# Two-layer differential attention, convolution and gated feed-forward model in fp32

A Trainium2 kernel in Tile, and a series of changes to it. Each change is traced through the code, then its result is given.

The kernel keeps activations transposed, with 1024 features as eight row blocks of 128 partitions and 1040 tokens along the free dimension. Each fp32 operand of the projections and feed-forward products is split into a rounded high part and a remainder in `F32R`, and `mm3` adds three matmuls per block into a PSUM bank. For each of two layers it runs attention head by head, with projections and gated convolution inputs woven in by Python generators, then adds the output projections into the eight `acc` rows and runs the feed-forward part as the seven products named in `PRODS`. Tiles rotate through tagged slots, among them 15 of tag `S`, 5 of tag `T` and the eight PSUM banks of `pj`, `sc` and `tr`. The framework derives the semaphores from the reads and writes of each tile, so the order in which the Python code emits the instructions fixes which value a read sees.

## The inputs

The reference program's inputs, by name, type and shape:

~~~text
x: float32 [1, 1024, 1024]
meta_tokens: float32 [16, 1024]
norm1_g: float32 [2, 1024]
w_in: float32 [2, 1024, 2560]
b_glu: float32 [2, 1024]
conv_w: float32 [2, 31, 512]
conv_b: float32 [2, 512]
conv_ln_g: float32 [2, 512]
conv_ln_b: float32 [2, 512]
lam_q1: float32 [2, 64]
lam_k1: float32 [2, 64]
lam_q2: float32 [2, 64]
lam_k2: float32 [2, 64]
subln_g: float32 [2, 128]
w_out: float32 [2, 1024, 1024]
norm2_g: float32 [2, 1024]
w_gate_up: float32 [2, 1024, 5632]
w_down: float32 [2, 2816, 1024]
final_g: float32 [1024]
~~~

## The kernel

This version passes the check below.

~~~python
import math
from contextlib import ExitStack
from itertools import chain
import numpy as np
import concourse.bass as bass
import concourse.tile as tile
from concourse import mybir
F32 = mybir.dt.float32
F32R = mybir.dt.float32r
BF16 = mybir.dt.bfloat16
AF = mybir.ActivationFunctionType
ALU = mybir.AluOpType
AX = mybir.AxisListType
P = 128
META = 16
L = 1040
D = 1024
KD = D // P
DEPTH = 2
NH = 4
HD = 64
CCH = 512
CW = 31
DFF = 2816
NF = DFF // P
EPS = 1e-5
GROUPS = ((3, 3, 3, 3, 3, 3, 4), (3, 3, 3, 3, 3, 3, 4))
NQ = 9
KCH = ((0, 400), (400, 912), (912, 1040))
CH0 = ((0, 272), (272, 656), (656, 1040))
CH1 = ((16, 528), (528, 1040))
HALVES = ((0, 528), (528, 1040))
CHF = ((16, 528), (528, 784), (784, 1040))
CHL = ((0, 352), (352, 696), (696, 1040))
SW = 1056
WB = 16
TW = 520
LA = 2
PRODS = ("a11", "s3", "s2", "s1", "a12", "a22", "s4")
OCN = (0, 4, 1, 5, 2, 6, 3, 7)
RA = 2.0
DVEJ = (0, 1)
BGSTEP = 2300.0
AHEAD = 1
CB = 2
SB = 15
PS_BUFS = {"pj": 3, "sc": 3, "tr": 2}
TB = 5
S8 = 8
NS = L // S8
PC = {}
def _cols():
    c = 0
    for l in range(DEPTH):
        for name, n in (("g1", 8), ("g2", 8), ("bglu", 8), ("cb", 4), ("lg", 4), ("lb", 4),
                        ("sub", 1), ("cw", 4 * CW)):
            PC[name, l] = c
            c += n
    PC["fg"] = c
    return c + 8
NPAR = _cols()
def key_chunks(n):
    m = -(-n // 512)
    b = [2 * (j * n // (2 * m)) for j in range(m)] + [n]
    return list(zip(b, b[1:]))
def tok(i):
    return (0, META) if i == 0 else (META + P * (i - 1), META + P * i)
def build(tc, xT, w_in, w_out, w_gu, w_down, params, lams, ctab, consts, tabs, outT):
    nc = tc.nc
    V, S, G, T_ = nc.vector, nc.scalar, nc.gpsimd, nc.tensor
    ctx = ExitStack()
    pool = lambda name, bufs, **kw: ctx.enter_context(tc.tile_pool(name=name, bufs=bufs, **kw))
    cp = pool("cp", 1)
    hp = pool("hp", 1)
    wp = pool("wp", 2)
    sp = pool("sp", 1)
    tp = pool("tp", 1)
    dp = pool("dp", 1, space=bass.MemoryType.DRAM)
    pp = pool("pp", 4, space=bass.MemoryType.PSUM)
    uid = [0]
    def nm(s):
        uid[0] += 1
        return f"{s}{uid[0]}"
    def big(dt=F32):
        return sp.tile([P, SW], dt, tag="S", name=nm("S"), bufs=SB)
    def pair(dt=F32):
        return sp.tile([P, 2, L], dt, tag="ST", name=nm("ST"), bufs=2)
    def ptile():
        return sp.tile([P, L + 4], F32, tag="p", name=nm("p"), bufs=4)
    def accs():
        a, b = pair(), pair()
        return [a[:, 0], a[:, 1], b[:, 0], b[:, 1]] + [ptile()[:, :L] for _ in range(4)]
    def tmp(dt=F32):
        return tp.tile([P, TW], dt, tag="T", name=nm("T"), bufs=TB)
    def slot(dt=F32):
        return wp.tile([P, 4 * P], dt, tag="w", name=nm("w"), bufs=WB)
    phase = []
    def open_phase(name):
        phase.append(ExitStack())
        phase.append(phase[0].enter_context(tc.tile_pool(name=name, bufs=1, reuse_waits="tile")))
    def close_phase():
        phase.pop()
        phase.pop().close()
    def small(n=NQ):
        return tp.tile([P, 16], F32, tag="small", name=nm("s"), bufs=16)
    def ps(tag):
        return pp.tile([P, 512], F32, tag=tag, name=nm(tag), bufs=PS_BUFS[tag])
    par = cp.tile([P, NPAR], F32, name="par")
    con = cp.tile([P, 2 * P + 16], F32, name="con")
    ones = cp.tile([P, P], F32, name="ones")
    onem = cp.tile([P, P], F32, name="onem")
    hh = [hp.tile([P, L], F32R, name=f"hh{k}") for k in range(KD)]
    hl = [hp.tile([P, L], F32R, name=f"hl{k}") for k in range(KD)]
    V.memset(ones, 1.0)
    V.memset(onem, 1.0 / CCH)
    def accum_sq(sqacc, first, src, c0, c1):
        if first:
            S.activation(sqacc[:, c0:c1], src, AF.Square)
        else:
            q = tmp()
            S.activation(q[:, :c1 - c0], src, AF.Square)
            V.tensor_tensor(sqacc[:, c0:c1], sqacc[:, c0:c1], q[:, :c1 - c0], op=ALU.add)
    ident = con[:, 0:P]
    mask = con[:, P:2 * P]
    m16 = con[:, 2 * P:2 * P + 16]
    nc.sync.dma_start(par, params)
    def col(name, l, i=0, n=1):
        c = PC[name, l] if l is not None else PC[name]
        return par[:, c + i:c + i + n]
    def rsqrt_cols(sq, n, blocks=range(NQ)):
        i0, i1 = blocks[0], blocks[-1] + 1
        pst = ps("sc")
        ms = small()
        V.memset(ms, 1.0)
        for i in blocks:
            a, b = tok(i)
            T_.matmul(pst[:b - a, i:i + 1], lhsT=sq[:, a:b], rhs=ones[:, 0:1], start=True, stop=True)
        f0 = max(i0, 1)
        V.tensor_scalar(ms[:, f0:i1], pst[:, f0:i1], 1.0 / n, EPS, op0=ALU.mult, op1=ALU.add)
        if i0 == 0:
            V.tensor_scalar(ms[:META, 0:1], pst[:META, 0:1], 1.0 / n, EPS, op0=ALU.mult, op1=ALU.add)
        rc = small()
        G.tensor_tensor(rc[:, i0:i1], ms[:, i0:i1], mhalf[:, i0:i1], op=ALU.pow)
        return rc
    def spread(rc, blocks=range(NQ), out=None):
        r = big() if out is None else out
        for k0, k1 in KCH:
            bl = [i for i in blocks if k0 <= tok(i)[0] < k1]
            if not bl:
                continue
            pb = ps("sc")
            dg = tmp()
            for i in bl:
                a, b = tok(i)
                n_ = b - a
                V.tensor_scalar(dg[:n_, a - k0:b - k0], ident[:n_, :n_], rc[:n_, i:i + 1], None, op0=ALU.mult)
                T_.matmul(pb[:, a - k0:b - k0], lhsT=ones[:n_, :], rhs=dg[:n_, a - k0:b - k0],
                          start=True, stop=True)
            lo, hi = tok(bl[0])[0], tok(bl[-1])[1]
            S.activation(r[:, lo:hi], pb[:, lo - k0:hi - k0], AF.Copy)
        return r
    mhalf = cp.tile([P, 16], F32, name="mhalf")
    S.activation(mhalf, ones[:, :16], AF.Copy, scale=-0.5)
    def wsplit(src, kn, scale=None, where=None):
        w = []
        for b0 in range(0, kn, 4):
            b1 = min(kn, b0 + 4)
            n = (b1 - b0) * P
            raw = slot()
            rw = raw[:, :n]
            nc.sync.dma_start(rw, src[:, b0:b1, :].rearrange("p k n -> p (k n)"))
            if where is None:
                hi, lo = slot(F32R)[:, :n], slot(F32R)[:, :n]
            else:
                hi, lo = where[:, b0 * P:b1 * P], where[:, (kn + b0) * P:(kn + b1) * P]
            if scale is None:
                S.activation(hi, rw, AF.Copy)
                V.tensor_tensor(lo, rw, hi.bitcast(F32), op=ALU.subtract)
            else:
                S.activation(hi, rw, AF.Copy, scale=scale)
                V.scalar_tensor_tensor(lo, rw, scale, hi.bitcast(F32), op0=ALU.mult, op1=ALU.subtract)
            w += [(hi[:, k * P:(k + 1) * P], lo[:, k * P:(k + 1) * P]) for k in range(b1 - b0)]
        return w
    plan, made = [], {}
    def make_plan(sub_ts):
        for l in range(DEPTH):
            for b in range(20):
                plan.append((("in", l, b), (w_in[l, b], KD), False))
            for n in range(KD):
                plan.append((("oa", l, n), (w_out[l, n, :, 0:4, :], 4, sub_ts[l]), False))
            for n in OCN:
                plan.append((("oc", l, n), (w_out[l, n, :, 4:8, :], 4), False))
            f0 = 0
            for gi, gn in enumerate(GROUPS[l]):
                for n in range(KD):
                    end = l == DEPTH - 1 and gi == len(GROUPS[l]) - 1
                    plan.append((("dn", l, gi, n), (w_down[l, n, :, f0:f0 + gn, :], gn), end and n >= 4))
                f0 += gn
    made_n = [0]
    def make(i):
        while made_n[0] <= i:
            k, args, own = plan[made_n[0]]
            made[k] = wsplit(*args, where=big(F32R) if own else None)
            made_n[0] += 1
    def fetch(*key):
        i = [p[0] for p in plan].index(key)
        make(i)
        j = i + AHEAD
        if j < len(plan) and not (plan[j][0][0] == "dn" and plan[j][0][3] == 0):
            make(j)
        return made.pop(key)
    def prefetch(*key):
        make([p[0] for p in plan].index(key))
    def mm3(out, w, xs, c0, c1):
        n = len(xs)
        for q, (wi, xi) in enumerate(((0, 0), (0, 1), (1, 0))):
            for k in range(n):
                T_.matmul(out, lhsT=w[k][wi], rhs=xs[k][xi][:, c0:c1],
                          start=(q == 0 and k == 0), stop=(q == 2 and k == n - 1))
    def mm3_some(out, w, xs, c0, c1, ks, first, last):
        for k in ks:
            for q, (wi, xi) in enumerate(((0, 0), (0, 1), (1, 0))):
                T_.matmul(out, lhsT=w[k][wi], rhs=xs[k][xi][:, c0:c1],
                          start=(first and q == 0 and k == ks[0]), stop=(last and q == 2 and k == ks[-1]))
    hs = list(zip(hh, hl))
    def split(hi, lo, src):
        S.activation(hi, src, AF.Copy)
        V.tensor_tensor(lo, src, hi.bitcast(F32), op=ALU.subtract)
    def gsplit(hi, lo, src, g):
        S.activation(hi, src, AF.Copy, scale=g)
        V.scalar_tensor_tensor(lo, src, g, hi.bitcast(F32), op0=ALU.mult, op1=ALU.subtract)
    def tt(o, a, b, op):
        V.tensor_tensor(o, a, b, op=op)
    bg, credit = [], [0.0]
    def tick(c):
        credit[0] += c
        while credit[0] >= BGSTEP:
            credit[0] -= BGSTEP
            if bg:
                bg.pop(0)()
    def flush():
        while bg:
            bg.pop(0)()
    def weave(main, filler, ratio):
        tm = tf = 0.0
        for c in main:
            tm += c
            tick(c)
            while tf < tm * ratio:
                x = next(filler, None)
                if x is None:
                    break
                tick(x)
                tf += x
    def drain(*gens):
        for g in gens:
            for c in g:
                tick(c)
    def drain_n(g, n):
        for _ in range(n):
            tick(next(g, 0.0))
    pads, turns = [], [0, 0]
    def make_pads():
        pads[:] = [[phase[1].tile([P, P], F32, tag=f"pad{i}{j}", name=nm("pad")) for j in range(2)]
                   for i in range(2)]
        for t in pads[0] + pads[1]:
            G.memset(t, 0.0)
    def padded(which):
        turns[which] += 1
        return pads[which][turns[which] % 2]
    def project_qk(l, h, cosr, sinr, st, pre=None):
        if pre is None:
            wa = fetch("in", l, 3 * h)
            wb = fetch("in", l, 3 * h + 1)
        else:
            done = []
            for c0, c1 in CH0:
                done.append((ps("pj"), ps("tr")))
            lag = 2
            steps = [(i, k + lag * i) for i in range(2) for k in range(KD)]
            for i, k in sorted(steps, key=lambda t: (t[1], t[0])):
                k -= lag * i
                for q, (x, y) in enumerate(((0, 0), (0, 1), (1, 0))):
                    if True:
                        for c, (c0, c1) in enumerate(CH0):
                            T_.matmul(done[c][i][:, :c1 - c0], lhsT=pre[i][k][x],
                                      rhs=hs[k][y][:, c0:c1], start=(k == 0 and q == 0),
                                      stop=(k == KD - 1 and q == 2))
        st += [pair(F32R) for _ in range(2)]
        if pre is not None:
            ab = [big(), big()]
            for c, (c0, c1) in enumerate(CH0):
                for i in range(2):
                    S.activation(ab[i][:, c0:c1], done[c][i][:, :c1 - c0], AF.Copy)
        for c, (c0, c1) in enumerate(CH0):
            n = c1 - c0
            if pre is None:
                pa, pb = ps("pj"), ps("pj" if h else "tr")
                mm3(pa[:, :n], wa, hs, c0, c1)
            else:
                pa, pb = ab[0][:, c0:c1], ab[1][:, c0:c1]
            t = [tmp() for _ in range(4)]
            tt(t[0][:, :n], pa[:, :n], cosr[:, c0:c1], ALU.mult)
            tt(t[1][:, :n], pa[:, :n], sinr[:, c0:c1], ALU.mult)
            yield 10 * n
            if pre is None:
                mm3(pb[:, :n], wb, hs, c0, c1)
            tt(t[2][:, :n], pb[:, :n], sinr[:, c0:c1], ALU.mult)
            tt(t[3][:, :n], pb[:, :n], cosr[:, c0:c1], ALU.mult)
            tt(t[0][:, :n], t[0][:, :n], t[2][:, :n], ALU.subtract)
            tt(t[1][:, :n], t[1][:, :n], t[3][:, :n], ALU.add)
            for x in range(2):
                split(st[0][:, x, c0:c1], st[1][:, x, c0:c1], t[x][:, :n])
            yield 10 * n
    def make_stacks(st):
        stacks = []
        for c in range(2):
            q = slice(32 * c, 32 * c + 32)
            k = slice(64 + 32 * c, 96 + 32 * c)
            three = []
            for parts in (((0, q), (1, q)), ((0, k), (0, k)), ((1, k), (1, k))):
                s = big(F32R)
                for j, (x, rows) in enumerate(parts):
                    nc.sync.dma_start(s[64 * j:64 * j + 64, :L].bitcast(F32), st[x][rows].bitcast(F32))
                three.append(s)
            stacks.append(three)
        return stacks
    def project_v(l, h, rcol, out):
        wv = fetch("in", l, 3 * h + 2)
        v0 = padded(0)
        vv = big()
        out += [v0, vv]
        def turn(vT, c0, c1):
            s0 = max(c0, META)
            if c0 == 0:
                px = ps("tr")
                T_.transpose(px[:META, :P], vT[:, 0:META], ident)
                S.activation(v0[:META, :], px[:META, :P], AF.Copy, scale=rcol[:META, 0:1])
            px = ps("tr")
            for a in range(s0, c1, P):
                T_.transpose(px[:, a - s0:a - s0 + P], vT[:, a - c0:a - c0 + P], ident)
            for a in range(s0, c1, P):
                i = 1 + (a - META) // P
                S.activation(vv[:, a - META:a - META + P], px[:, a - s0:a - s0 + P], AF.Copy,
                             scale=rcol[:, i:i + 1])
        prev = None
        for c0, c1 in CH0:
            pv = ps("pj")
            mm3(pv[:, :c1 - c0], wv, hs, c0, c1)
            vT = tmp()
            S.activation(vT[:, :c1 - c0], pv[:, :c1 - c0], AF.Copy)
            if prev:
                turn(*prev)
            prev = (vT, c0, c1)
            yield 10 * (c1 - c0) + 300
        turn(*prev)
    def attention(l, h, stacks, v0, vv, nlam, cats, fin):
        q0 = 1 if l == DEPTH - 1 else 0
        oall = big()
        o0 = phase[1].tile([META, P], F32, tag="o0", name=nm("o0"), bufs=2)
        ss = small()
        zz = [small(), small()]
        V.memset(ss, 1.0)
        V.memset(zz[0], 1.0)
        def scores(i):
            qa, qb = tok(i)
            sz = qb - qa
            p = []
            for c in range(2):
                qs, kk, kl = stacks[c]
                pt = ptile()
                nch = 0
                for k0, k1 in key_chunks(qb):
                    n = k1 - k0
                    pc = ps("sc")
                    T_.matmul(pc[:sz, :n], lhsT=qs[:, qa:qb], rhs=kk[:, k0:k1], start=True, stop=False)
                    T_.matmul(pc[:sz, :n], lhsT=qs[:, qa:qb], rhs=kl[:, k0:k1], start=False, stop=True)
                    e = min(k1, qa)
                    if e > k0:
                        V.tensor_scalar(pt[:sz, k0:e], pc[:sz, :e - k0], 1.0, None, op0=ALU.mult, op1=ALU.max,
                                        accum_out=pt[:sz, qb + nch:qb + nch + 1])
                        nch += 1
                V.tensor_tensor(pt[:sz, qa:qb], pc[:sz, qa - k0:n], mask[:sz, :sz], op=ALU.add)
                nmx = small()
                V.tensor_reduce(nmx[:sz, 0:1], pt[:sz, qa:qb + nch], op=ALU.max, axis=AX.X, negate=True)
                S.activation(pt[:sz, :qb], pt[:sz, :qb], AF.Exp, bias=nmx[:sz, 0:1], accum_out=zz[c][:sz, i:i + 1])
                p.append(pt)
            z = small()
            V.reciprocal(z[:sz, 0:1], zz[1][:sz, i:i + 1])
            V.tensor_scalar(z[:sz, 4:5], z[:sz, 0:1], zz[0][:sz, i:i + 1], nlam[:sz], op0=ALU.mult, op1=ALU.mult)
            V.scalar_tensor_tensor(p[0][:sz, :qb], p[1][:sz, :qb], z[:sz, 4:5], p[0][:sz, :qb],
                                   op0=ALU.mult, op1=ALU.add)
            return p[0]
        def turn(i, a):
            qa, qb = tok(i)
            sz = qb - qa
            blocks = []
            gs = [(1, min(4, i + 1))] + [(g, min(g + 4, i + 1)) for g in range(4, i + 1, 4)]
            for g, ge in gs:
                ptg = ps("tr")
                if g == 1:
                    T_.transpose(ptg[:META, 384:384 + sz], a[:sz, 0:META], ident[:sz, :sz])
                    aT0 = padded(1)
                    S.activation(aT0[:META, :sz], ptg[:META, 384:384 + sz], AF.Copy)
                    blocks.append((aT0[:, :sz], v0))
                    if ge <= g:
                        continue
                aT = phase[1].tile([P, 512], F32, tag="aT", name=nm("aT"), bufs=3)
                for j in range(g, ge):
                    ka, kb = tok(j)
                    T_.transpose(ptg[:, (j - g) * P:(j - g + 1) * P], a[:sz, ka:kb], ident[:sz, :sz])
                S.activation(aT[:, :(ge - g) * P], ptg[:, :(ge - g) * P], AF.Copy)
                for j in range(g, ge):
                    blocks.append((aT[:, (j - g) * P:(j - g + 1) * P], vv[:, (j - 1) * P:j * P]))
            return blocks
        def values(i, blocks):
            qa, qb = tok(i)
            sz = qb - qa
            po = ps("tr")
            for j, (lh, rh) in enumerate(blocks):
                T_.matmul(po[:sz, :P], lhsT=lh, rhs=rh, start=(j == 0), stop=(j == len(blocks) - 1))
            dst = o0[:, :] if i == 0 else oall[:, (i - 1) * P:i * P]
            S.activation(dst, po[:sz, :P], AF.Copy)
            S.activation(po[:sz, :P], po[:sz, :P], AF.Square, accum_out=ss[:sz, i:i + 1])
        prev = None
        for i in range(q0, NQ):
            if prev is not None:
                blocks = turn(*prev)
                yield 107 * prev[0] + 107
            a = scores(i)
            yield 4 * tok(i)[1] / 2.4 + 100
            if prev is not None:
                values(prev[0], blocks)
                yield 220 * prev[0] + 220
            prev = (i, a)
        blocks = turn(*prev)
        yield 107 * NQ
        values(prev[0], blocks)
        yield 220 * NQ
        fin.append((q0, ss, zz[0], o0, oall, cats))
    def finalize(q0, ss, z0, o0, oall, cats):
        r0 = small()
        V.reciprocal(r0[:, :NQ], z0[:, :NQ])
        cat = big()
        cats.append(cat)
        f = small()
        tt(f[:, :NQ], r0[:, :NQ], r0[:, :NQ], ALU.mult)
        tt(f[:, :NQ], f[:, :NQ], ss[:, :NQ], ALU.mult)
        V.tensor_scalar(f[:, :NQ], f[:, :NQ], 1.0 / P, EPS, op0=ALU.mult, op1=ALU.add)
        f2 = small()
        G.tensor_tensor(f2[:, :NQ], f[:, :NQ], mhalf[:, :NQ], op=ALU.pow)
        tt(f2[:, :NQ], f2[:, :NQ], r0[:, :NQ], ALU.mult)
        for k0, k1 in KCH:
            pc = ps("tr")
            s0 = k0
            for i in range(q0, NQ):
                a, b = tok(i)
                if a < k0 or a >= k1:
                    continue
                n = b - a
                if i == q0:
                    s0 = a
                src = o0[:, :] if i == 0 else oall[:, (i - 1) * P:i * P]
                V.tensor_scalar(src, src, f2[:n, i:i + 1], None, op0=ALU.mult)
                T_.transpose(pc[:, a - k0:b - k0], src, ident[:n, :n])
            S.activation(cat[:, s0:k1], pc[:, s0 - k0:k1 - k0], AF.Copy)
    def glu(l, j, rs, out):
        z = big()
        ct = None
        if j not in DVEJ:
            ct = phase[1].tile([P, 320], F32, tag="ct", name=nm("ct"), bufs=2)
            nc.sync.dma_start(ct, ctab[l, j])
        out.append((z, ct))
        if j in DVEJ:
            ph = lambda c0, c1: z[:, c0:c1].rearrange("p (n s) -> p n s", s=S8)
        else:
            ph = lambda c0, c1: z[:, :L].rearrange("p (s n) -> p n s", s=S8)[:, c0 // S8:c1 // S8, :]
        ns = lambda t, n: t[:, :n].rearrange("p (n s) -> p n s", s=S8)
        w = fetch("in", l, 12 + 2 * j)
        for c0, c1 in CH0:
            n = c1 - c0
            pa = ps("pj")
            mm3(pa[:, :n], w, hs, c0, c1)
            tt(ph(c0, c1), ns(pa, n), ns(rs[:, c0:c1], n), ALU.mult)
            yield 10 * n
        w = fetch("in", l, 13 + 2 * j)
        for c0, c1 in CH0:
            n = c1 - c0
            pg = ps("pj")
            mm3(pg[:, :n], w, hs, c0, c1)
            t = tmp()
            tt(t[:, :n], pg[:, :n], rs[:, c0:c1], ALU.mult)
            S.activation(t[:, :n], t[:, :n], AF.Sigmoid, bias=col("bglu", l, 4 + j))
            V.scalar_tensor_tensor(ph(c0, c1), ph(c0, c1), col("bglu", l, j), ns(t, n),
                                   op0=ALU.add, op1=ALU.mult)
            yield 10 * n
    def conv_dve(l, j, z, out):
        y = big()
        cw = lambda o: col("cw", l, (CW - 1 - o) * 4 + j)
        bg.append(lambda: V.tensor_scalar(y[:, :L], z[:, :L], cw(0), col("cb", l, j), op0=ALU.mult, op1=ALU.add))
        for o in range(1, CW):
            bg.append(lambda o=o: V.scalar_tensor_tensor(y[:, o:L], z[:, :L - o], cw(o), y[:, o:L],
                                                         op0=ALU.mult, op1=ALU.add))
        bg.append(lambda: S.activation(z[:, :L].rearrange("p (s n) -> p n s", s=S8),
                                       y[:, :L].rearrange("p (n s) -> p n s", s=S8), AF.Copy))
        out[j] = z
    def conv(l, j, z, ct, out):
        xf = big()
        xv = xf.rearrange("p (g n) -> p g n", g=8)
        V.memset(xv[:, :, 0:2], 0.0)
        for g in range(8):
            nc.sync.dma_start(xv[:, g, 2:2 + NS],
                              z[16 * g:16 * g + 16, :L].rearrange("c (s n) -> c s n", s=S8))
        y = big()
        out[j] = y
        py = None
        for g in range(8):
            w = phase[1].tile([P, 5 * P], F32, tag="cw", name=nm("cw"), bufs=CB)
            wv = w[:, :].rearrange("p (d c r) -> p d c r", d=5, c=16)
            a = ct[:, 40 * g:40 * g + 40].rearrange("p (d r) -> p d r", d=5)
            (G if l == 0 and j == 1 else V).tensor_tensor(wv, a.unsqueeze(2).broadcast_to([P, 5, 16, S8]),
                            m16.unsqueeze(1).unsqueeze(3).broadcast_to([P, 5, 16, S8]), op=ALU.mult)
            if g % 3 == 0:
                py = ps("sc")
            o = (g % 3) * NS
            for d in range(5):
                a = 0 if d <= 2 else 2
                T_.matmul(py[:, o + a:o + NS], lhsT=w[:, d * P:(d + 1) * P],
                          rhs=xv[:, g, 2 + a - d:2 + NS - d], start=(d == 0), stop=(d == 4))
            yield 1085
            if g % 3 == 2 or g == 7:
                g0 = g - g % 3
                ysb = tmp()
                S.activation(ysb[:, :o + NS], py[:, :o + NS], AF.Copy)
                for gg in range(g0, g + 1):
                    nc.sync.dma_start(y[16 * gg:16 * gg + 16, :L].rearrange("c (r n) -> c r n", r=S8),
                                      ysb[:, (gg - g0) * NS:(gg - g0 + 1) * NS])
        S.activation(y[:, :L], y[:, :L], AF.Identity, bias=col("cb", l, j))
        yield 0
    def conv_norm(l, ys, cats):
        sq = big()
        for c0, c1 in CHL:
            n = c1 - c0
            pm = ps("sc")
            for j in range(4):
                T_.matmul(pm[:, :n], lhsT=onem, rhs=ys[j][:, c0:c1], start=(j == 0), stop=(j == 3))
            for j in range(4):
                tt(ys[j][:, c0:c1], ys[j][:, c0:c1], pm[:, :n], ALU.subtract)
                accum_sq(sq, j == 0, ys[j][:, c0:c1], c0, c1)
            yield 2400
        rc = rsqrt_cols(sq, CCH)
        yield 3000
        r = spread(rc)
        yield 1500
        for j in range(4):
            tt(ys[j][:, :L], ys[j][:, :L], r[:, :L], ALU.mult)
            c = big()
            S.activation(c[:, :L].rearrange("p (n s) -> p s n", s=S8),
                         ys[j][:, :L].rearrange("p (s n) -> p s n", s=S8), AF.Silu,
                         scale=col("lg", l, j), bias=col("lb", l, j))
            ys[j] = c
            yield 2000
        for j in range(4):
            hi, lo = big(F32R), big(F32R)
            split(hi[:, :L], lo[:, :L], ys[j][:, :L])
            cats.append((hi, lo))
        yield 0
    nlams, subs = [], []
    def small_params(l):
        lam_init = 0.8 - 0.6 * math.exp(-0.3 * l)
        lt = tmp()
        nc.sync.dma_start(lt[:, :4 * HD], lams[l])
        lq = lt[:, :4 * HD].rearrange("p (a b d) -> p a b d", a=2, b=2)
        le = small()
        tt(lq[:, :, 0, :], lq[:, :, 0, :], lq[:, :, 1, :], ALU.mult)
        V.tensor_reduce(le[:, 0:2], lq[:, :, 0, :], op=ALU.add, axis=AX.X)
        S.activation(le[:, 2:4], le[:, 0:2], AF.Exp)
        nlam_t = nlams[l]
        V.scalar_tensor_tensor(nlam_t, le[:, 3:4], -lam_init, le[:, 2:3], op0=ALU.add, op1=ALU.subtract)
        sub_t = subs[l]
        V.tensor_scalar(sub_t, col("sub", l), 1.0 - lam_init, None, op0=ALU.mult)
    xraw = big()
    nc.sync.dma_start(xraw[:, :L], xT[0])
    for l in range(DEPTH):
        nlams.append(cp.tile([P, 1], F32, name=nm("nlam")))
        subs.append(cp.tile([P, 1], F32, name=nm("subs")))
    make_plan(subs)
    for l in range(DEPTH):
        open_phase(f"mix{l}")
        make_pads()
        last = l == DEPTH - 1
        chunks = CH1 if last else CH0
        if l == 0:
            hsrc = [xT[n] for n in range(KD)]
            hsave = [dp.tile([P, L], F32, name=f"hs{n}") for n in range(KD)]
        else:
            hsrc = hsave
        pre = None
        if l == 0:
            raws = []
            pre = []
            sqacc = big()
            for k in range(KD):
                if k in (0, 2):
                    pre.append(fetch("in", 0, k // 2))
                raw = big() if k else xraw
                raws.append(raw)
                if k:
                    nc.sync.dma_start(raw[:, :L], xT[k])
                gsplit(hh[k], hl[k], raw[:, :L], col("g1", 0, k))
                for c0, c1 in HALVES:
                    t = raw[:, c0:c1]
                    S.activation(sqacc[:, c0:c1] if k == 0 else t, t, AF.Square)
                    if k:
                        tt(sqacc[:, c0:c1], sqacc[:, c0:c1], t, ALU.add)
            nc.sync.dma_start(con, consts)
        rcol = rsqrt_cols(sqacc, D)
        rs = spread(rcol)
        cosr, sinr = big(), big()
        for t, i in ((cosr, 0), (sinr, 1)):
            nc.sync.dma_start(t[:, :L], tabs[i])
        for c0, c1 in CH0:
            for t in (cosr, sinr):
                tt(t[:, c0:c1], t[:, c0:c1], rs[:, c0:c1], ALU.mult)
        acats, ccats, ys, zs = [], [], [None] * 4, []
        def wout_attn(n):
            w = fetch("oa", l, n)
            t = acc[n]
            for c0, c1 in chunks:
                po = ps("pj")
                mm3(po[:, :c1 - c0], w, acats, c0, c1)
                tt(t[:, c0:c1], po[:, :c1 - c0], t[:, c0:c1], ALU.add)
                yield 5 * (c1 - c0)
        def glus(js):
            for j in js:
                yield from glu(l, j, rs, zs)
                if j in DVEJ:
                    conv_dve(l, j, zs[j][0], ys)
        st, vs = [], []
        drain(project_qk(l, 0, cosr, sinr, st, pre))
        if l == 0:
            for i in range(DEPTH):
                small_params(i)
        cats, fin = [], []
        for h in range(NH):
            stacks = make_stacks(st)
            vs = []
            drain(project_v(l, h, rcol, vs))
            if fin:
                finalize(*fin.pop())
            st = []
            if h + 2 == NH:
                fill, ratio = chain(project_qk(l, h + 1, cosr, sinr, st), glus((0,))), RA
            elif h + 1 < NH:
                fill, ratio = project_qk(l, h + 1, cosr, sinr, st), 1.3
            else:
                fill, ratio = glus((1, 2)), 1.8
            weave(attention(l, h, stacks, *vs, nlams[l], cats, fin), fill, ratio)
            drain(fill)
        fill = glus((3,))
        drain_n(fill, 2)
        finalize(*fin.pop())
        weave(conv(l, 2, *zs[2], ys), fill, 2.4)
        drain(fill)
        for cat in cats:
            hi, lo = big(F32R), big(F32R)
            a = chunks[0][0]
            split(hi[:, a:L], lo[:, a:L], cat[:, a:L])
            acats.append((hi, lo))
        acc = accs()
        for n in range(KD):
            nc.sync.dma_start(acc[n][:, chunks[0][0]:], hsrc[n][:, chunks[0][0]:])
        fill = chain(wout_attn(0), wout_attn(1))
        weave(conv(l, 3, *zs[3], ys), fill, 1.6)
        drain(fill)
        flush()
        fill = chain(*[wout_attn(n) for n in range(2, KD)])
        weave(conv_norm(l, ys, ccats), fill, 1.0)
        drain(fill)
        t0 = chunks[0][0]
        H = (L - t0) // 2
        half = ((t0, t0 + H), (t0 + H, L))
        sub = ((0, H),) if H <= 512 else ((0, H // 2), (H // 2, H))
        sqacc = big()
        homes = hh + hl
        xc = {q: [None] * 4 for q in PRODS}
        def forms(k):
            (a0, a1), (b0, b1) = half
            x, y = acc[k], acc[k + 4]
            g, e = col("g2", l, k), col("g2", l, k + 4)
            stt = lambda o, a, sc, b, op: V.scalar_tensor_tensor(o, a, sc, b, op0=ALU.mult, op1=op)
            s1, s2, s3, s4, d = [tmp()[:, :H] for _ in range(5)]
            src = {"a11": (x[:, a0:a1], g), "a12": (y[:, a0:a1], e), "s1": (d, g), "s2": (s2, None),
                   "s3": (s3, None), "a22": (s1, None), "s4": (s4, None)}
            def hi(q):
                t = homes.pop(0) if homes else big(F32R)
                xc[q][k] = (t[:, 0:H], t[:, TW:TW + H])
                a, sc = src[q]
                S.activation(xc[q][k][0], a, AF.Copy, **({} if sc is None else {"scale": sc}))
            def lo(q):
                h, t = xc[q][k]
                a, sc = src[q]
                if sc is None:
                    tt(t, a, h.bitcast(F32), ALU.subtract)
                else:
                    stt(t, a, sc, h.bitcast(F32), ALU.subtract)
            S.activation(s4, y[:, b0:b1], AF.Copy, scale=e)
            hi("a11")
            tt(d, x[:, b0:b1], x[:, a0:a1], ALU.subtract)
            stt(s3, x[:, b0:b1], g, s4, ALU.subtract)
            lo("a11")
            hi("s3")
            yield
            stt(s2, d, g, s4, ALU.subtract)
            hi("s1")
            hi("s2")
            stt(s1, y[:, a0:a1], e, s2, ALU.add)
            lo("s3")
            yield
            hi("a12")
            hi("a22")
            lo("s2")
            lo("s1")
            yield
            hi("s4")
            lo("a12")
            lo("a22")
            lo("s4")
            yield
        def squares(n):
            for c0, c1 in half:
                accum_sq(sqacc, n == 0, acc[n][:, c0:c1], c0, c1)
            yield
        raws, made7 = {}, {}
        def load7(j):
            raws[j] = []
            for t, h in ((0, 0), (1, 0), (1, 1), (0, 1)):
                r = slot()
                nc.sync.dma_start(r, w_gu[l, j, t, :, 4 * h:4 * h + 4, :].rearrange("p k n -> p (k n)"))
                raws[j].append(r)
        def hilo(j, q, src):
            hi, lo = slot(F32R), slot(F32R)
            split(hi, lo, src)
            made7[j, q] = (hi, lo)
        def prep(j, q):
            if j not in raws:
                load7(j)
            r = raws[j]
            g1, u1, u2, g2 = r[:4]
            if q == "a11":
                hilo(j, q, g1)
            elif q == "s3":
                x = slot()
                tt(x, u1, g1, ALU.subtract)
                hilo(j, q, x)
            elif q == "s2":
                x, y = slot(), slot()
                tt(x, u1, u2, ALU.add)
                tt(y, g1, x, ALU.subtract)
                r += [x, y]
                hilo(j, q, y)
            elif q == "a12":
                hilo(j, q, g2)
            elif q == "s1":
                hilo(j, q, r[4])
            elif q == "a22":
                hilo(j, q, u2)
            else:
                x = slot()
                tt(x, g2, r[5], ALU.add)
                hilo(j, q, x)
                del raws[j]
        steps = [(j, q) for j in range(NF) for q in PRODS]
        nprep = [0]
        def ahead(i):
            while nprep[0] < min(len(steps), i + 1):
                j, q = steps[nprep[0]]
                prep(j, q)
                if q == "s1" and j + 1 < NF:
                    load7(j + 1)
                nprep[0] += 1
        def product(outs, j, q, first):
            w = made7.pop((j, q))
            for c, (s0, s1) in enumerate(sub):
                for p, (wi, xi) in enumerate(((0, 0), (0, 1), (1, 0))):
                    for k in range(4):
                        T_.matmul(outs[c][:, :s1 - s0], lhsT=w[wi][:, k * P:(k + 1) * P],
                                  rhs=xc[q][k][xi][:, s0:s1], start=(first and p == 0 and k == 0),
                                  stop=(p == 2 and k == 3), skip_group_check=True)
        todo = []
        def some(n):
            while n and todo:
                if next(todo[0], 0) == 0:
                    todo.pop(0)
                else:
                    n -= 1
        no = 0
        for i, n in enumerate(OCN):
            w = fetch("oc", l, n)
            t = acc[n]
            for c0, c1 in chunks:
                po = ps(("pj", "tr")[no % 2])
                no += 1
                mm3(po[:, :c1 - c0], w, ccats, c0, c1)
                tt(t[:, c0:c1], po[:, :c1 - c0], t[:, c0:c1], ALU.add)
                some(1)
            if i % 2:
                todo.append(forms(n - 4))
                if i < 5:
                    todo += [squares(n - 4), squares(n)]
        ahead(1)
        some(99)
        todo += [squares(n) for n in OCN[4:]]
        close_phase()
        open_phase(f"ffn{l}")
        sb = [ps("sc") for _ in sub]
        for c, (s0, s1) in enumerate(sub):
            T_.matmul(sb[c][:, :s1 - s0], lhsT=xc["a11"][0][0][:, :P], rhs=xc["a11"][0][0][:, s0:s1],
                      start=True, stop=True)
        jobs, later, sq = [], [], [None]
        nd = [0]
        def down(gi, f0, gn, mids):
            end = gi == len(GROUPS[l]) - 1
            ws = {}
            if end:
                sq[0] = big()
            if end and last:
                order = [(n, [c]) for c in CHF for n in range(KD)]
                rf = big()
            else:
                order = [(n, chunks) for n in range(KD)]
            def settle(n, c0, c1, po):
                t = acc[n]
                tt(t[:, c0:c1], po[:, :c1 - c0], t[:, c0:c1], ALU.add)
                if end:
                    if not last:
                        gsplit(hh[n][:, c0:c1], hl[n][:, c0:c1], t[:, c0:c1], col("g1", l + 1, n))
                    accum_sq(sq[0], n == 0, t[:, c0:c1], c0, c1)
            outs = [(n, c) for n, cs in order for c in cs]
            owed = []
            def close(c):
                c0, c1 = c
                bl = range(1 + (c0 - META) // P, 1 + (c1 - META) // P)
                spread(rsqrt_cols(sq[0], D, bl), bl, rf)
                for m in range(KD):
                    t = acc[m]
                    V.scalar_tensor_tensor(t[:, c0:c1], t[:, c0:c1], col("fg", None, m), rf[:, c0:c1],
                                           op0=ALU.mult, op1=ALU.mult)
                    nc.sync.dma_start(outT[m, :, c0 - META:c1 - META], t[:, c0:c1])
            early = 4 if end else 0
            pos = []
            for n, (c0, c1) in outs[:early]:
                if n not in ws:
                    ws[n] = fetch("dn", l, gi, n)
                po = ps(("pj", "tr")[len(pos) % 2])
                pos.append(po)
                mm3_some(po[:, :c1 - c0], ws[n], mids, c0, c1, range(gn - 1), True, False)
            for (n, (c0, c1)), po in zip(outs, pos):
                mm3_some(po[:, :c1 - c0], ws[n], mids, c0, c1, [gn - 1], False, True)
                settle(n, c0, c1, po)
            for i, (n, (c0, c1)) in enumerate(outs):
                if i >= early:
                    if n not in ws:
                        ws[n] = fetch("dn", l, gi, n)
                    po = ps(("pj", "sc")[nd[0] % 2])
                    nd[0] += 1
                    mm3(po[:, :c1 - c0], ws[n], mids, c0, c1)
                    settle(n, c0, c1, po)
                if end and not last and c1 == L:
                    nc.sync.dma_start(hsave[n], acc[n])
                if end and last:
                    if owed and n == 2:
                        close(owed.pop())
                    if n == KD - 1:
                        owed.append((c0, c1))
            for c in owed:
                close(c)
        f0 = gi = 0
        mids = []
        i = 0
        for j in range(NF):
            gn = GROUPS[l][gi]
            m = len(mids)
            mh, ml = (big(F32R), big(F32R)) if m == 0 else (None, None) if m == 3 else [
                phase[1].tile([P, L], F32R, tag="m", name=nm("m"), bufs=4) for _ in range(2)]
            for q in PRODS:
                ahead(i + LA)
                if q == "a11":
                    sa = [ps("pj") for _ in sub]
                    product(sa, j, q, True)
                    for c, (s0, s1) in enumerate(sub):
                        S.activation(sb[c][:, :s1 - s0], sa[c][:, :s1 - s0], AF.Copy)
                elif q == "s3":
                    sd = [ps("tr") for _ in sub]
                    product(sd, j, q, True)
                    v1 = tmp()
                    for c, (s0, s1) in enumerate(sub):
                        S.activation(v1[:, s0:s1], sd[c][:, :s1 - s0], AF.Copy)
                elif q == "s2":
                    product(sb, j, q, False)
                    v0 = tmp()
                    for c, (s0, s1) in enumerate(sub):
                        S.activation(v0[:, s0:s1], sb[c][:, :s1 - s0], AF.Copy)
                elif q == "a12":
                    product(sa, j, q, False)
                    z0 = tmp()[:, :H]
                    for c, (s0, s1) in enumerate(sub):
                        tt(z0[:, s0:s1], sa[c][:, :s1 - s0], rs[:, half[0][0] + s0:half[0][0] + s1], ALU.mult)
                    S.activation(z0, z0, AF.Silu)
                elif q == "s1":
                    product(sb, j, q, False)
                    for c, (s0, s1) in enumerate(sub):
                        tt(v1[:, s0:s1], sb[c][:, :s1 - s0], v1[:, s0:s1], ALU.add)
                elif q == "a22":
                    product(sd, j, q, False)
                    tt(z0, z0, rs[:, half[0][0]:half[0][1]], ALU.mult)
                    for c, (s0, s1) in enumerate(sub):
                        tt(v0[:, s0:s1], sd[c][:, :s1 - s0], v0[:, s0:s1], ALU.add)
                    tt(z0, z0, v0[:, :H], ALU.mult)
                else:
                    product(sb, j, q, False)
                    z1 = tmp()[:, :H]
                    for c, (s0, s1) in enumerate(sub):
                        tt(z1[:, s0:s1], sb[c][:, :s1 - s0], rs[:, half[1][0] + s0:half[1][0] + s1], ALU.mult)
                    S.activation(z1, z1, AF.Silu)
                    if m == 3:
                        mh, ml = big(F32R), big(F32R)
                    split(mh[:, half[0][0]:half[0][1]], ml[:, half[0][0]:half[0][1]], z0)
                if q == "a11":
                    for f in later:
                        f()
                    later.clear()
                    if jobs:
                        prefetch("dn", l, jobs[0][0], 0)
                if j == 0:
                    some(2)
                    bl = range(1 if last else 0, NQ)
                    if q == "s2":
                        some(99)
                        rc = rsqrt_cols(sqacc, D, bl)
                    if q == "s1":
                        rs = spread(rc, bl)
                if j == NF - 1 and q == "s1":
                    prefetch("dn", l, len(GROUPS[l]) - 1, 0)
                if q == "s3":
                    for job in jobs:
                        down(*job)
                    jobs.clear()
                i += 1
            def finish(z1=z1, v1=v1, mh=mh, ml=ml):
                h0, h1 = half[1]
                tt(z1, z1, rs[:, h0:h1], ALU.mult)
                tt(z1, z1, v1[:, :H], ALU.mult)
                split(mh[:, h0:h1], ml[:, h0:h1], z1)
            later.append(finish)
            mids.append((mh, ml))
            if len(mids) == gn:
                jobs.append((gi, f0, gn, mids))
                f0 += gn
                gi += 1
                mids = []
        for f in later:
            f()
        for job in jobs:
            down(*job)
        sqacc = sq[0]
        close_phase()
    ctx.close()
def _layout(i):
    f = np.float32
    c = np.ascontiguousarray
    a = {k: np.asarray(v) for k, v in i.items()}
    x = np.concatenate([a["meta_tokens"], a["x"][0]], axis=0)
    out = {"xT": c(x.T.reshape(KD, P, L))}
    blk = lambda w: w.reshape(w.shape[0], -1, P, w.shape[2])
    wi = a["w_in"]
    cols = []
    for h in range(NH):
        for half in range(2):
            for base in (0, 512):
                for cc in range(2):
                    s = base + (h * 2 + cc) * HD + 32 * half
                    cols.append(np.arange(s, s + 32))
        cols.append(np.arange(1024 + h * P, 1024 + (h + 1) * P))
    for j in range(4):
        cols.append(np.arange(1536 + j * P, 1536 + (j + 1) * P))
        cols.append(np.arange(2048 + j * P, 2048 + (j + 1) * P))
    wi = wi[:, :, np.concatenate(cols)]
    nb = lambda w: c(blk(w).reshape(DEPTH, -1, P, w.shape[2] // P, P).transpose(0, 3, 2, 1, 4))
    out["w_in"] = nb(wi)
    out["w_out"] = nb(a["w_out"])
    gu = nb(a["w_gate_up"])
    out["w_gu"] = c(gu.reshape(DEPTH, 2, NF, P, KD, P).transpose(0, 2, 1, 3, 4, 5))
    out["w_down"] = nb(a["w_down"])
    par = np.zeros((P, NPAR), f)
    put = lambda name, l, v: par.__setitem__((slice(None), slice(PC[name, l], PC[name, l] + v.shape[1])), v)
    pk = lambda v: v.reshape(-1, P).T
    lams = []
    for l in range(DEPTH):
        put("g1", l, pk(a["norm1_g"][l]))
        put("g2", l, pk(a["norm2_g"][l]))
        put("bglu", l, pk(a["b_glu"][l]))
        put("cb", l, pk(a["conv_b"][l]))
        put("lg", l, pk(a["conv_ln_g"][l]))
        put("lb", l, pk(a["conv_ln_b"][l]))
        put("sub", l, pk(a["subln_g"][l]))
        put("cw", l, pk(a["conv_w"][l].reshape(-1)))
        lam = np.concatenate([a["lam_q1"][l], a["lam_k1"][l], a["lam_q2"][l], a["lam_k2"][l]])
        lams.append(np.broadcast_to(lam, (P, 4 * HD)))
    par[:, PC["fg"]:PC["fg"] + 8] = pk(a["final_g"])
    out["params"] = par
    out["lams"] = c(np.stack(lams))
    ct = np.zeros((DEPTH, 4, 16, S8, 8, 5, S8), f)
    cw = a["conv_w"].reshape(DEPTH, CW, 4, 8, 16)
    for s in range(S8):
        for d in range(5):
            for r in range(S8):
                off = S8 * d + r - s
                if 0 <= off < CW:
                    ct[:, :, :, s, :, d, r] = cw[:, CW - 1 - off].transpose(0, 1, 3, 2)
    out["ctab"] = ct.reshape(DEPTH, 4, P, 320)
    con = np.zeros((P, 2 * P + 16), f)
    con[:, :P] = np.eye(P, dtype=f)
    con[:, P:2 * P] = np.where(np.arange(P)[None, :] <= np.arange(P)[:, None], 0.0, -1e30)
    con[np.arange(P), 2 * P + np.arange(P) // S8] = 1.0
    out["consts"] = con
    pos = np.arange(L, dtype=f)
    inv = (10000.0 ** (-np.arange(0, HD, 2, dtype=f) / f(HD))).astype(f)
    ang = (pos[None, :] * inv[:, None]).astype(f)
    tab = np.stack([np.cos(ang.astype(np.float64)), np.sin(ang.astype(np.float64))])
    tab = np.tile(tab, (1, 4, 1))
    tab[:, :64] *= HD ** -0.5
    out["tabs"] = tab.astype(f)
    return out
_ORDER = ("xT", "w_in", "w_out", "w_gu", "w_down", "params", "lams", "ctab", "consts", "tabs")
def kernel(**inputs):
    import concourse.bacc as _bacc
    from concourse.bass_utils import run_bass_kernel_spmd as _run
    lay = _layout(inputs)
    nc = _bacc.Bacc("TRN2", target_bir_lowering=False, num_devices=1, dynamic_dma_scratch_size=1024)
    arrays, args = {}, []
    for name in _ORDER:
        arr = np.ascontiguousarray(lay[name])
        arrays[f"in_{name}"] = arr
        args.append(nc.dram_tensor(f"in_{name}", arr.shape, mybir.dt.from_np(arr.dtype), kind="ExternalInput").ap())
    args.append(nc.dram_tensor("out_T", (KD, P, L - META), F32, kind="ExternalOutput").ap())
    with tile.TileContext(nc) as tc:
        build(tc, *args)
    r = _run(nc, [arrays], core_ids=[0])
    got = np.asarray(r.results[0]["out_T"])
    return np.ascontiguousarray(got.reshape(D, L - META).T)[None]
~~~

## The check

Each version is built for the chip and then run in the instruction-level simulator with its race detector on. The run must end, and the outputs must be finite and agree with the reference within bounds. A version can fail by a data race (a PSUM bank conflict among them), a semaphore race, a deadlock, NaN or inf, wrong values, a read of memory that it has not written, or a refusal by the build. The simulator fills memory that was never written with NaN and refuses most reads of bytes that still belong to an earlier tile. Tile gives a tile its slot at its first write; tiles of one tag take their slots in the order in which the code first writes them, while other ready work may be reordered; a deadlock over slots is found when the kernel is built.

## Change 1, to the kernel above

~~~diff
--- before.py
+++ after.py
@@ -730,7 +730,7 @@
         def squares(n):
             for c0, c1 in half:
                 accum_sq(sqacc, n == 0, acc[n][:, c0:c1], c0, c1)
-            yield
+                yield
         raws, made7 = {}, {}
         def load7(j):
             raws[j] = []
~~~

The change moves the `yield` of `squares` inside its loop, so that each half of a row becomes a step of its own for `some`. Two things are to be checked: whether both halves of `sqacc` hold the squares of all eight rows before `rsqrt_cols` reads them, and whether the `n == 0` step of each half comes before every step that adds to that half.

`half` has two entries, so each `squares(n)` now yields twice and the eight generators give 16 steps. The `OCN` loop queues rows 0, 4, 1 and 5 between four `forms` of four yields each, 24 steps in all, and the `some(99)` ahead of `close_phase()` empties `todo`. Then `todo += [squares(n) for n in OCN[4:]]` adds eight steps for rows 2, 6, 3 and 7. In block `j == 0`, `some(2)` takes two steps at `a11`, two at `s3` and two at `s2`. The `some(99)` under `if q == "s2":` takes the last two, and `rsqrt_cols(sqacc, D, bl)` is the next line. Both halves are complete when it reads.

`some` advances only `todo[0]` and pops it when `next(todo[0], 0)` gives 0; a bare `yield` gives `None`, which counts as a step. `squares(0)` is queued ahead of all other `squares`. Both of its halves are therefore written into `sqacc` by `AF.Square` before `squares(4)` emits its first add. The two halves are disjoint columns.

Verdict: it passes the check.

Result: the version passed the check.

## Change 2, on top of change 1

~~~diff
--- before.py
+++ after.py
@@ -787,13 +787,18 @@
                         T_.matmul(outs[c][:, :s1 - s0], lhsT=w[wi][:, k * P:(k + 1) * P],
                                   rhs=xc[q][k][xi][:, s0:s1], start=(first and p == 0 and k == 0),
                                   stop=(p == 2 and k == 3), skip_group_check=True)
-        todo = []
-        def some(n):
-            while n and todo:
-                if next(todo[0], 0) == 0:
-                    todo.pop(0)
-                else:
-                    n -= 1
+        todo, first, second = [], [], []
+        def some(n, form=True):
+            while n and (todo or (form and (first or second))):
+                q = (second or first or todo) if form else todo
+                x = next(q[0], 0)
+                if x == 0:
+                    q.pop(0)
+                    continue
+                if x == "second":
+                    halves.append(q.pop(0))
+                n -= 1
+        halves = []
         no = 0
         for i, n in enumerate(OCN):
             w = fetch("oc", l, n)
@@ -933,13 +938,10 @@
                     if jobs:
                         prefetch("dn", l, jobs[0][0], 0)
                 if j == 0:
-                    some(2)
-                    bl = range(1 if last else 0, NQ)
-                    if q == "s2":
+                    some(6)
+                    if q == "s1":
                         some(99)
-                        rc = rsqrt_cols(sqacc, D, bl)
-                    if q == "s1":
-                        rs = spread(rc, bl)
+                        rc = rsqrt_cols(sqacc, D, range(1 if last else 0, NQ))
                 if j == NF - 1 and q == "s1":
                     prefetch("dn", l, len(GROUPS[l]) - 1, 0)
                 if q == "s3":
~~~

The change gives `some` the extra queues `first` and `second`, raises its count in the first feed-forward block, moves `rsqrt_cols` to `s1` and removes the `spread` call there. Two things are to be checked: whether `sqacc` is complete when `rsqrt_cols` reads it, and whether the `rs` that scales the feed-forward products holds the second norm's factors.

At the start of block `j == 0`, `todo` holds `squares` for rows 2, 6, 3 and 7, two steps each. `first` and `second` are empty lists, so `second or first or todo` selects `todo`, and a `None` from `yield` is neither 0 nor `"second"`. `some(6)` takes six steps at `a11` and the last two at `s3`. `rsqrt_cols` runs at `s1`, so `sqacc` is complete and `rc` holds the second norm's factors.

`rc` goes no further: with `rs = spread(rc, bl)` removed, the assignment of `rs` in the layer is `rs = spread(rcol)`, made at its top. `rcol` comes from the squares of the layer's input, before the attention and convolution projections were added into `acc`. At `a12` the line `tt(z0[:, s0:s1], sa[c][:, :s1 - s0], rs[...` multiplies by that tile, and `a22`, `s4` and `finish` do the same. The gate passes through `AF.Silu` with the wrong scale, and the product with the other branch carries it again. The old tile is written on every column, so the values are finite, and the feed-forward outputs of both layers are wrong.

Verdict: it gives wrong values.

Result: the version gave wrong values.

~~~text
output 0 (1, 1024, 1024): relative error 7.637e-01 (under 2e-2 is asked for); farthest at (0, 995, 592): -7.06854248046875 for 3.900956153869629
~~~

## Change 3, to the kernel above

~~~diff
--- before.py
+++ after.py
@@ -903,6 +903,8 @@
                         S.activation(v0[:, s0:s1], sb[c][:, :s1 - s0], AF.Copy)
                 elif q == "a12":
                     product(sa, j, q, False)
+                    if j == 0:
+                        rs = spread(rc, range(1 if last else 0, NQ))
                     z0 = tmp()[:, :H]
                     for c, (s0, s1) in enumerate(sub):
                         tt(z0[:, s0:s1], sa[c][:, :s1 - s0], rs[:, half[0][0] + s0:half[0][0] + s1], ALU.mult)
@@ -933,13 +935,10 @@
                     if jobs:
                         prefetch("dn", l, jobs[0][0], 0)
                 if j == 0:
-                    some(2)
-                    bl = range(1 if last else 0, NQ)
-                    if q == "s2":
+                    some(6)
+                    if q == "s1":
                         some(99)
-                        rc = rsqrt_cols(sqacc, D, bl)
-                    if q == "s1":
-                        rs = spread(rc, bl)
+                        rc = rsqrt_cols(sqacc, D, range(1 if last else 0, NQ))
                 if j == NF - 1 and q == "s1":
                     prefetch("dn", l, len(GROUPS[l]) - 1, 0)
                 if q == "s3":
~~~

The change runs the pending squares in larger steps, moves `rsqrt_cols` from `s2` to `s1`, and moves `spread` into the `a12` branch of the first block. Two things are to be checked: whether `rc` and the new `rs` are written before the first `z0` multiply reads them, and whether tags `sc` and `T` have a slot for `spread` while `sb`, `v0` and `v1` are held.

`PRODS` puts `s1` just before `a12`, and `if j == 0:` stands below the chain of branches. The four queued `squares` have one step each, so `some(6)` at `a11` runs them all, and `rsqrt_cols` at `s1` reads a complete `sqacc` and writes `rc`. In the next pass the `a12` branch calls `spread` above the `tt(z0` line that reads `rs`. Its blocks cover columns 0–1039 in layer 0 and 16–1039 in layer 1, the same columns as `half`.

`sc` has 3 buffers. `sb` holds two in layer 0, where `H` is 520, and one in layer 1. The third serves `pst` and then each `pb`, which is freed by the activation into `r`. A `ps` tile is a whole bank, and the Trainium skill, "PSUM — Partial Sum Buffer", states that a group's first matmul clears written-bits only in its own bank, so the open sums in `sb` survive. `T` has 5 slots: `v0` and `v1` hold two, and three remain for the `dg` tiles, each freed by its matmuls, and for `z0`.

Verdict: it passes the check.

Result: the version passed the check.

## Change 4, on top of change 3

~~~diff
--- before.py
+++ after.py
@@ -689,9 +689,11 @@
             x, y = acc[k], acc[k + 4]
             g, e = col("g2", l, k), col("g2", l, k + 4)
             stt = lambda o, a, sc, b, op: V.scalar_tensor_tensor(o, a, sc, b, op0=ALU.mult, op1=op)
-            s1, s2, s3, s4, d = [tmp()[:, :H] for _ in range(5)]
-            src = {"a11": (x[:, a0:a1], g), "a12": (y[:, a0:a1], e), "s1": (d, g), "s2": (s2, None),
-                   "s3": (s3, None), "a22": (s1, None), "s4": (s4, None)}
+            src = {"a11": (x[:, a0:a1], g), "a12": (y[:, a0:a1], e)}
+            def new(q, sc=None):
+                t = tmp()[:, :H]
+                src[q] = (t, sc)
+                return t
             def hi(q):
                 t = homes.pop(0) if homes else big(F32R)
                 xc[q][k] = (t[:, 0:H], t[:, TW:TW + H])
@@ -704,33 +706,40 @@
                     tt(t, a, h.bitcast(F32), ALU.subtract)
                 else:
                     stt(t, a, sc, h.bitcast(F32), ALU.subtract)
+            hi("a11")
+            d = new("s1", g)
+            tt(d, x[:, b0:b1], x[:, a0:a1], ALU.subtract)
+            hi("s1")
+            lo("a11")
+            yield
+            lo("s1")
+            yield "second"
+            s4 = new("s4")
             S.activation(s4, y[:, b0:b1], AF.Copy, scale=e)
-            hi("a11")
-            tt(d, x[:, b0:b1], x[:, a0:a1], ALU.subtract)
+            s3 = new("s3")
             stt(s3, x[:, b0:b1], g, s4, ALU.subtract)
-            lo("a11")
             hi("s3")
-            yield
+            s2 = new("s2")
             stt(s2, d, g, s4, ALU.subtract)
-            hi("s1")
             hi("s2")
-            stt(s1, y[:, a0:a1], e, s2, ALU.add)
             lo("s3")
             yield
             hi("a12")
+            s1 = new("a22")
+            stt(s1, y[:, a0:a1], e, s2, ALU.add)
+            lo("s2")
+            yield
             hi("a22")
-            lo("s2")
-            lo("s1")
-            yield
             hi("s4")
             lo("a12")
+            yield
             lo("a22")
             lo("s4")
             yield
         def squares(n):
             for c0, c1 in half:
                 accum_sq(sqacc, n == 0, acc[n][:, c0:c1], c0, c1)
-            yield
+                yield
         raws, made7 = {}, {}
         def load7(j):
             raws[j] = []
@@ -787,13 +796,18 @@
                         T_.matmul(outs[c][:, :s1 - s0], lhsT=w[wi][:, k * P:(k + 1) * P],
                                   rhs=xc[q][k][xi][:, s0:s1], start=(first and p == 0 and k == 0),
                                   stop=(p == 2 and k == 3), skip_group_check=True)
-        todo = []
-        def some(n):
-            while n and todo:
-                if next(todo[0], 0) == 0:
-                    todo.pop(0)
-                else:
-                    n -= 1
+        todo, first, second = [], [], []
+        def some(n, form=True):
+            while n and (todo or (form and (first or second))):
+                q = (second or first or todo) if form else todo
+                x = next(q[0], 0)
+                if x == 0:
+                    q.pop(0)
+                    continue
+                if x == "second":
+                    halves.append(q.pop(0))
+                n -= 1
+        halves = []
         no = 0
         for i, n in enumerate(OCN):
             w = fetch("oc", l, n)
@@ -804,13 +818,18 @@
                 mm3(po[:, :c1 - c0], w, ccats, c0, c1)
                 tt(t[:, c0:c1], po[:, :c1 - c0], t[:, c0:c1], ALU.add)
                 some(1)
+            if i == 4:
+                ahead(1)
             if i % 2:
-                todo.append(forms(n - 4))
-                if i < 5:
-                    todo += [squares(n - 4), squares(n)]
-        ahead(1)
-        some(99)
-        todo += [squares(n) for n in OCN[4:]]
+                while not halves:
+                    some(1)
+                second.append(halves.pop())
+                todo += [squares(n - 4), squares(n)]
+            else:
+                first.append(forms(n))
+        while second:
+            some(1)
+        ahead(2)
         close_phase()
         open_phase(f"ffn{l}")
         sb = [ps("sc") for _ in sub]
~~~

The change splits `forms` into two halves with temporaries taken on demand, schedules them through `first`, `second` and `halves`, and moves the feed-forward `rsqrt_cols` call's surrounding steps only through new queueing of `squares`. Two things are to be checked: whether tag `S` can supply the tiles `hi` takes after `homes` empties while `ccats` is live, and whether tag `T` suffices with `d` held across both halves.

`homes` has 16 tiles. `forms(0)` and `forms(1)` take 7 each, and `forms(2)` takes the last two for `a11` and `s1`, so `big` supplies 5 tiles to `forms(2)` and 7 to `forms(3)`. `forms(3)` enters `second` only after row 7's matmuls. While those still read the 8 tiles of `ccats`, at most the 5 of `forms(2)` and the `a11` and `s1` of `forms(3)` are added: 15 of 15. The other five are written in `while second:`, after the last reader of `ccats` in the code. `sqacc` is first written later still, since `some` reaches `todo` only when `second` and `first` are empty.

`d` is one `T` tile, and `s4`, `s3`, `s2` and `s1` are four more: 5 of 5. `some` serves `second` before `first`, so the next `d` is taken only after the earlier `forms` has ended. The 16 steps of `squares` follow: one in `while second:`, then 6, 6 and 3 at `a11`, `s3` and `s2`. All come before `rsqrt_cols` at `s1`. `forms(n)` enters `first` after row `n` is added, its part ahead of `yield "second"` reads `x` alone, and it enters `second` after row `n + 4` is added.

Verdict: it passes the check.

Result: the version passed the check.

## Change 5, on top of change 4

~~~diff
--- before.py
+++ after.py
@@ -739,7 +739,7 @@
         def squares(n):
             for c0, c1 in half:
                 accum_sq(sqacc, n == 0, acc[n][:, c0:c1], c0, c1)
-                yield
+            yield
         raws, made7 = {}, {}
         def load7(j):
             raws[j] = []
~~~

The change moves the `yield` of `squares` out of its loop, so that one step of `some` squares both halves of a row. Two things are to be checked: whether tag `T` can serve both `q` tiles of one step beside the temporaries that `forms` still holds, and whether every `squares` generator has finished before `rsqrt_cols` reads `sqacc` at `s1`.

`some` picks `second or first or todo`, and the `squares` lie in `todo`. Through the `OCN` loop every step goes to a `forms` generator. The last call in `while second:` finds `forms(3)` exhausted, pops it and goes on to `squares(0)`. All reads of the five `forms` temporaries therefore precede it in the code, and with `n == 0` it takes no `q` at all. Every other step takes two `q` tiles, each freed by the add that follows it. At `a11` six such steps rotate through the five slots of `T`; at `s3` `squares(7)` needs two beside `v1`, three of five.

The eight generators now give eight steps: one in `while second:`, six from `some(6)` at `a11` for rows 4, 1, 5, 2, 6 and 3, and row 7 at `s3`. At `s1` the `some(99)` has nothing left to run, and `rsqrt_cols(sqacc, D, ...)` follows it. `squares(0)` was queued first and wrote both halves before any add, so `sqacc` holds all eight rows.

Verdict: it passes the check.

Result: the version passed the check.
